# A change to a kernel

A Trainium2 kernel in Tile for eight cores. Each change is traced through the code before it is run; then its result is given, and at the end why.

## The inputs

From the reference program:

~~~python
D_MODEL = 1024
BATCH = 1
SEQ = 512
DEPTH = 1
GRID_W = 64
CTX_LEN = 256
HEAD_DIM = 64
ROPE_THETA = 10000.0
NORM_EPS = 1e-6
Q_BLOCK = 128
DIFF_HEADS = 4
DIFF_V_DIM = 2 * HEAD_DIM
DIFF_WIDTH = DIFF_HEADS * DIFF_V_DIM
GQA_Q_HEADS = 8
GQA_KV_HEADS = 2
GQA_GROUP = GQA_Q_HEADS // GQA_KV_HEADS
GQA_WIDTH = GQA_Q_HEADS * HEAD_DIM
MIX_WIDTH = DIFF_WIDTH + GQA_WIDTH
GQA_KV_WIDTH = GQA_KV_HEADS * HEAD_DIM
IN_COLS = 3 * DIFF_WIDTH + GQA_WIDTH + 2 * GQA_KV_WIDTH
_IN_SPLITS = (DIFF_WIDTH, 2 * DIFF_WIDTH, 3 * DIFF_WIDTH,
              3 * DIFF_WIDTH + GQA_WIDTH, 3 * DIFF_WIDTH + GQA_WIDTH + GQA_KV_WIDTH)
PEER_HEADS = 8
PEER_N_KEYS = 128
PEER_N_EXPERTS = PEER_N_KEYS * PEER_N_KEYS
PEER_QUERY_DIM = 256
PEER_HALF = PEER_QUERY_DIM // 2
PEER_TOPK = 16
PEER_CHUNK = 128
kernel_name = "hymba_diffattn_gqa_peer_dit"
_drawn_inputs = setup_float32
def setup_float32(seed: int = 0) -> dict:
    key = jax.random.key(0)
    ks = jax.random.split(key, 24)
    D = D_MODEL
    nrm = lambda k, shape, s: jax.random.normal(k, shape, jnp.float32) * s
    return {
        "x": nrm(ks[0], (BATCH, SEQ, D), 1.0),
        "c": nrm(ks[1], (BATCH, D), 1.0),
        "ctx": nrm(ks[2], (BATCH, CTX_LEN, D), 1.0),
        "c_ctx": nrm(ks[3], (D,), 1.0),
        "w_mod": nrm(ks[4], (DEPTH, D, 6 * D), 0.5 * D ** -0.5),
        "b_mod": nrm(ks[5], (DEPTH, 6 * D), 0.01),
        "norm1_g": 1.0 + nrm(ks[6], (DEPTH, D), 0.02),
        "norm2_g": 1.0 + nrm(ks[7], (DEPTH, D), 0.02),
        "w_in": nrm(ks[8], (DEPTH, D, IN_COLS), D ** -0.5),
        "w_out": nrm(ks[9], (DEPTH, MIX_WIDTH, D), MIX_WIDTH ** -0.5),
        "diff_lq1": nrm(ks[10], (DEPTH, HEAD_DIM), 0.1),
        "diff_lk1": nrm(ks[11], (DEPTH, HEAD_DIM), 0.1),
        "diff_lq2": nrm(ks[12], (DEPTH, HEAD_DIM), 0.1),
        "diff_lk2": nrm(ks[13], (DEPTH, HEAD_DIM), 0.1),
        "diff_subln_g": 1.0 + nrm(ks[14], (DEPTH, DIFF_V_DIM), 0.02),
        "gqa_q_norm_g": 1.0 + nrm(ks[15], (DEPTH, HEAD_DIM), 0.02),
        "gqa_k_norm_g": 1.0 + nrm(ks[16], (DEPTH, HEAD_DIM), 0.02),
        "peer_wq": nrm(ks[17], (DEPTH, D, PEER_HEADS * PEER_QUERY_DIM), D ** -0.5),
        "peer_subkeys": nrm(ks[18], (DEPTH, PEER_HEADS, 2, PEER_N_KEYS, PEER_HALF), PEER_HALF ** -0.5),
        "peer_u": nrm(ks[19], (DEPTH, PEER_N_EXPERTS, D), D ** -0.5),
        "peer_v": nrm(ks[20], (DEPTH, PEER_N_EXPERTS, D), (PEER_HEADS * PEER_TOPK) ** -0.5),
        "final_norm_g": 1.0 + nrm(ks[21], (D,), 0.02),
    }
def setup_float32(seed=0):
    import zlib
    import numpy as np
    out = dict(_drawn_inputs(seed))
    spreads = {}
    factors = {'b_mod': 5.908,
     'norm1_g': 8.0,
     'norm2_g': 8.0,
     'diff_lq1': 8.0,
     'diff_lq2': 4.989,
     'diff_subln_g': 8.0,
     'gqa_q_norm_g': 8.0,
     'gqa_k_norm_g': 8.0,
     'peer_wq': 3.715,
     'peer_subkeys': 3.704,
     'peer_u': 4.157,
     'peer_v': 3.704,
     'final_norm_g': 2.743}
    for name, (base, spread) in spreads.items():
        noise = np.random.default_rng([zlib.crc32(name.encode()), seed]).standard_normal(out[name].shape)
        drawn = base * np.exp(spread * noise) if base else spread * noise
        out[name] = __import__('jax').numpy.asarray(drawn.astype(out[name].dtype))
    for name, factor in factors.items():
        out[name] = (out[name] * factor).astype(out[name].dtype)
    return out
def setup_inputs():
    return {k: jnp.asarray(v).astype(jnp.bfloat16) for k, v in setup_float32(0).items()}
~~~

## The kernel

This version passes the check below. Parts that the changes do not touch are left out, as marked.

~~~python
import contextlib
import math
import ml_dtypes
import numpy as np
import concourse.bass as bass
from concourse import mybir
BF = mybir.dt.bfloat16
F16 = mybir.dt.float16
F32 = mybir.dt.float32
U32 = mybir.dt.uint32
I32 = mybir.dt.int32
AF = mybir.ActivationFunctionType
OP = mybir.AluOpType
AX = mybir.AxisListType
EPS = 1e-6
LIMIT = 171008
KEEP = ("x1T", "h2", "gfr", "qT", "wq")
def input_shard_spec():
    eight = ("core_a", "core_b", "hbm")
    return {
        "peer_wq": (None, None, eight),
        "peer_subkeys": (None, eight, None, None, None),
        "peer_u": (None, eight, None),
        "peer_v": (None, eight, None),
    }
# ... lines 26 to 42 left out
def kernel(tc, ins, outs):
    nc = tc.nc
    V, S, P, T, SY = nc.vector, nc.scalar, nc.gpsimd, nc.tensor, nc.sync
# ... lines 46 to 52 left out
    iota = np.tile(np.arange(128, dtype=np.float32), (128, 1))
    iota16 = np.tile(np.repeat(np.arange(16, dtype=np.float32), 16), (128, 1))
# ... lines 55 to 59 left out
    with contextlib.ExitStack() as st:
        cp = st.enter_context(tc.sbuf_pool(name="cp", bufs=1))
        fx = st.enter_context(tc.sbuf_pool(name="fx", bufs=1))
        wk = st.enter_context(tc.sbuf_pool(name="wk", bufs=2))
        ps = st.enter_context(tc.psum_pool(name="ps", bufs=1))
        def bank(shape, dt, name, tag="b"):
            return ps.tile(shape, dt, name=name, tag=tag, bufs=2)
        def bank2(name):
            return ps.tile([128, 1024], F32, name=name, tag="s2", bufs=2)
        held, freed = [], []
        def big(shape, dt, name):
            size = -(-int(np.prod(shape[1:])) * mybir.dt.size(dt) // 32) * 32
            if size <= 600 or name in KEEP:
                return fx.tile(shape, dt, name=name)
            spots = {0, LIMIT - size} | {b for _, b, _ in held} | {a - size for a, _, _ in held if a >= size}
            spots |= {e for pair in freed for e in pair}
            best = None
            for lo in spots:
                hi = lo + size
                if hi > LIMIT or any(a < hi and lo < b for a, b, _ in held):
                    continue
                age = max([n + 1 for n, (a, b) in enumerate(freed) if a < hi and lo < b], default=0)
                key = (age, lo if size > 2100 else -lo, lo)
                if best is None or key < best:
                    best = key
            assert best is not None, (name, size, sorted(held))
            lo = best[2]
            held.append((lo, lo + size, name))
            return cp.tile(shape, dt, name=name, offset=lo)
        def done(*names):
            for n in names:
                for h in [x for x in held if x[2] == n]:
                    held.remove(h)
                    freed.append(h[:2])
# ... lines 94 to 100 left out
        yr = [big([128, 1024], BF, f"yr{q}") for q in range(4)]
        shared = [mod1[:], mod2[:], oR[:], hT[0][:], hT[1][:]] + [t[:] for t in cr + Gr + pr + yr]
        cc = st.enter_context(tc.collective(replica_groups=[list(range(8))], shared_outs=shared, sems=27))
        sem = list(cc.sems)
        def send(dst, src, i, **kw):
            inc = cc.remote_dma_broadcast_einops(dst, src, remote_sem=sem[i], **kw)
            cc.wait_inc(sem[i], inc, acquire=[dst])
# ... lines 108 to 112 left out
        S.dma_start(out=rows[0:8, :], in_=ins["c"][0].rearrange("(k p) -> k p", p=128))
        S.dma_start(out=rows[8:16, :], in_=ins["c_ctx"][:].rearrange("(k p) -> k p", p=128))
        bcst_t = big([128, 1536], BF, "bcst_t")
        S.dma_start(out=bcst_t[:, 0:128], in_=bcst_d[:, 0:128])
        wm1 = big([128, 8, 256], BF, "wm1")
        SY.dma_start(out=wm1[:], in_=ins["w_mod"][0].rearrange("(k p) n -> p k n", p=128)[:, :, bass.ds(pid * 256, 256)])
        xn = [big([128, 2, 1024], BF, f"xn{i}") for i in range(3)]
        P.dma_start(out=rows[16:64, :], in_=ins["b_mod"][0].rearrange("(k p) -> k p", p=128))
        P.dma_start(out=rows[64:72, :], in_=ins["norm1_g"][0].rearrange("(k p) -> k p", p=128))
        SY.dma_start(out=xn[0][:], in_=ins["ctx"][0].rearrange("(q p) d -> p q d", p=128))
        x_src = ins["x"][0].rearrange("(q p) d -> p q d", p=128)
        SY.dma_start(out=xn[1][:, 0, :], in_=x_src[:, 0, :])
        idb = bcst_t[:, 0:128]
# ... lines 126 to 131 left out
        QL = big([128, 4, 2, 128], F16, "QL")
        P.memset(QL[:], 0.0)
        def rsqrt_mean(dst, src, n):
            S.activation(dst, src, AF.Ln, scale=1.0 / n, bias=epst[: dst.shape[0], :])
            S.activation(dst, dst, AF.Exp, scale=-0.5)
# ... lines 137 to 145 left out
        CV = big([128, 8, 2, 2], F16, "CV")
# ... lines 147 to 150 left out
        for j in range(2):
            for k in range(8):
                T.matmul(mps[:, j, :, :], lhsT=wm1[:, k, j * 128 : (j + 1) * 128], rhs=CV[:, k, :, :], start=(k == 0), stop=(k == 7))
        def keep_warm(n, rhs, lhsT):
            warm = bank([128, 512], F32, "warm", tag="s2")
            for _ in range(n):
                T.matmul(warm[:], lhsT=lhsT, rhs=rhs, start=True, stop=True)
# ... lines 158 to 162 left out
        wi = big([128, 8, 448], BF, "wi")
        w_in = ins["w_in"][0].rearrange("(k p) n -> p k n", p=128)
        V.tensor_copy(wi[:, 0, 0:1], mine1[:, 0:1])
        rope = big([128, 2, 2, 4, 64], F32, "rope")
        rope_src = rope_d[:, :].rearrange("p (g a q d) -> p g a q d", g=2, a=2, q=4)
        gqk = big([128, 2, 64], BF, "gqk")
        for lo, n, off in ((0, 64, pid * 64 + 512), (64, 64, (pid // 4) * 64 + 2048), (128, 64, pid * 64), (192, 64, pid * 64 + 1536),
                           (256, 128, (pid // 2) * 128 + 1024), (384, 64, (pid // 4) * 64 + 2176)):
            SY.dma_start(out=wi[:, :, lo : lo + n], in_=w_in[:, :, bass.ds(off, n)])
            if lo == 192:
                SY.dma_start(out=rope[:, 1], in_=rope_src[:, 1])
                SY.dma_start(out=gqk[:, 0, :], in_=ins["gqa_q_norm_g"][0].partition_broadcast(128))
                SY.dma_start(out=gqk[:, 1, :], in_=ins["gqa_k_norm_g"][0].partition_broadcast(128))
            if lo == 64:
                SY.dma_start(out=xn[1][:, 1, :], in_=x_src[:, 1, :])
                SY.dma_start(out=xn[2][:], in_=x_src[:, 2:4, :])
        idh = big([128, 128], F16, "idh")
        V.tensor_copy(idh[:], idb)
        SY.dma_start(out=rope[:, 0], in_=rope_src[:, 0])
        wm2 = big([128, 8, 512], BF, "wm2")
        for i in range(2):
            SY.dma_start(out=wm2[:, 4 * i : 4 * i + 4, :],
                         in_=ins["w_mod"][0].rearrange("(k p) n -> p k n", p=128)[:, 4 * i : 4 * i + 4, bass.ds(pid * 512 + 2048, 512)])
        SY.dma_start(out=rows[72:80, :], in_=ins["norm2_g"][0].rearrange("(k p) -> k p", p=128))
        SY.dma_start(out=rows[80:81, :], in_=ins["diff_subln_g"][:, :])
        lamv = big([128, 4, 64], BF, "lamv")
        for i, n in enumerate(("diff_lq1", "diff_lk1", "diff_lq2", "diff_lk2")):
            SY.dma_start(out=lamv[:, i, :], in_=ins[n][0].partition_broadcast(128))
        xo = big([64, 1024], BF, "xo")
        xrr = ins["x"][0].rearrange("(q r t) d -> q r t d", q=4, r=8)
        for q in range(4):
            SY.dma_start(out=xo[q * 16 : (q + 1) * 16, :], in_=xrr[q, bass.ds(pid, 1), :, :].rearrange("r t d -> (r t) d"))
        skn = big([128, 2, 128], BF, "skn")
        SY.dma_start(out=skn[:], in_=ins["peer_subkeys"][0, 0].rearrange("a n d -> n a d"))
        gfw = big([128, 128], BF, "gfw")
        for g in range(8):
            SY.dma_start(out=gfw[g * 16 : (g + 1) * 16, :], in_=ins["final_norm_g"][g * 128 : (g + 1) * 128].partition_broadcast(16))
        wo = big([128, 8, 1024], BF, "wo")
        for i in range(4):
            SY.dma_start(out=wo[:, 2 * i : 2 * i + 2, :], in_=ins["w_out"][0].rearrange("(k p) n -> p k n", p=128)[:, 2 * i : 2 * i + 2, :])
        wq = big([128, 8, 256], BF, "wq")
        SY.dma_start(out=wq[:], in_=ins["peer_wq"][0].rearrange("(k p) n -> p k n", p=128))
        cst_t = big([128, 256], F32, "cst_t")
        SY.dma_start(out=cst_t[:], in_=cst_d[:, :])
        SY.dma_start(out=bcst_t[:, 128:1536], in_=bcst_d[:, 128:1536])
        idf = cst_t[:, 0:128]
        blk8 = cst_t[:, 128:256]
        xT = big([128, 8, 768], BF, "xT")
        ss = big([128, 6], F32, "ss")
        rs = big([128, 6], F32, "rs")
        def sq(q):
            junk = wk.tile([128, 1024], BF, name="junk", bufs=1)
            S.activation(junk[:], xn[q // 2][:, q % 2, :], AF.Square, accum_out=ss[:, q : q + 1])
        def xtrans(q):
            xp = bank([128, 8, 128], BF, "xp", tag="u")
            for k in range(8):
                T.transpose(xp[:, k, :], xn[q // 2][:, q % 2, k * 128 : (k + 1) * 128], idb)
            return xp
        def xcopy(q, xp, copy):
            copy(xT[:, :, q * 128 : (q + 1) * 128], xp[:])
        def gram(dst, q):
            for k in range(8):
                xq = xT[:, k, q * 128 : (q + 1) * 128]
                T.matmul(dst, lhsT=xq, rhs=xq, start=(k == 0), stop=(k == 7))
        def diag(q, src):
            junkd = wk.tile([128, 128], BF, name="junkd", bufs=1)
            V.scalar_tensor_tensor(junkd[:], src, 1.0, idb, op0=OP.mult, op1=OP.mult, accum_out=ss[:, q : q + 1])
        def ln_mean(dst, src):
            S.activation(dst, src, AF.Ln, scale=1.0 / 1024, bias=epst[:])
        xcopy(0, xtrans(0), V.tensor_copy)
        sq(0)
        sq(1)
        xcopy(1, xtrans(1), S.copy)
        rp2 = bank([128, 72], BF, "rp2")
        T.transpose(rp2[:], rows[0:72, :], idb[0:72, 0:72])
        V.tensor_copy(cols[:, 16:72], rp2[:, 16:72])
        bm = cols[:, 16:64]
# ... lines 240 to 242 left out
        A = big([128, 8, 2], F32, "A")
        AH = big([128, 8, 2], F32, "AH")
        AL = big([128, 8, 2], F32, "AL")
        B = big([128, 8, 2], F32, "B")
        SH = big([128, 8, 2, 2], F16, "SH")
# ... lines 248 to 251 left out
        V.tensor_copy(SH[:, :, :, 0], B[:])
        V.tensor_scalar_mul(AL[:], A[:], 2097153.0)
        V.tensor_sub(SH[:, :, :, 1], B[:], SH[:, :, :, 0])
        V.tensor_sub(AH[:], AL[:], A[:])
        V.tensor_sub(AH[:], AL[:], AH[:])
        V.tensor_sub(AL[:], A[:], AH[:])
        FH = [big([128, 8, 128], F16, f"FH{i}") for i in range(3)]
        FL = [big([128, 8, 128], F16, f"FL{i}") for i in range(3)]
        FV = [big([128, 8, 192], F16, f"FV{i}") for i in range(2)]
        def fold_hi(i, c0, w, ks):
            for k in ks:
                V.tensor_scalar_mul(FH[i][:, k, :], wi[:, k, c0 : c0 + 128], AH[:, k, w : w + 1])
        def fold_act(i, c0, w, ks):
            for k in ks:
                S.activation(FL[i][:, k, :], wi[:, k, c0 : c0 + 128], AF.Copy, scale=AL[:, k, w : w + 1])
        def fold(i, c0, w):
            fold_hi(i, c0, w, range(8))
            for k in range(0, 8, 2):
                V.tensor_scalar_mul(FL[i][:, k, :], wi[:, k, c0 : c0 + 128], AL[:, k, w : w + 1])
            fold_act(i, c0, w, range(1, 8, 2))
        shp = bank([128, 4, 2, 2], F32, "shp")
        shs = big([128, 4, 2], F32, "shs")
# ... lines 274 to 276 left out
        COL = (0, 128, 256, 320)
        def shift(b0, b1):
            for b in range(b0, b1):
                for k in range(8):
                    T.matmul(shp[:, b, :, :], lhsT=wi[:, k, COL[b] : COL[b] + 128], rhs=SH[:, k, :, :], start=(k == 0), stop=(k == 7))
        def shift_evac(b0, b1):
            V.tensor_reduce(shs[:, b0:b1, :], shp[:, b0:b1, :, :], axis=AX.X, op=OP.add)
            V.tensor_copy(shx[:, 0, b0:b1, :], shs[:, b0:b1, :])
            V.tensor_sub(shx[:, 1, b0:b1, :], shs[:, b0:b1, :], shx[:, 0, b0:b1, :])
        def spread(dst, parts):
            for w, b, o in parts:
                i0 = 64 if b == 3 else 0
                for a in range(2):
                    T.matmul(dst[:, o : o + 128 - i0], lhsT=shx[:, a, b, w : w + 1].to_broadcast([128, 128]), rhs=idh[:, i0:128], start=(a == 0), stop=(a == 1))
        fold(1, 0, 1)
        xcopy(2, xp2, S.copy)
        del xp2
        keep_warm(2, xn[0][:, 0, 0:512], idb)
        shift(0, 1)
        xp3 = xtrans(3)
# ... lines 297 to 299 left out
        CT = big([128, 2, 4, 2, 64], F32, "CT")
        ST = big([128, 2, 4, 2, 64], F32, "ST")
# ... lines 302 to 308 left out
        for g in (1, 0):
# ... lines 310 to 312 left out
            P.tensor_mul(ST[:, g, :, 1, :], rope[:, g, 1, :, :], gkf[:, 1, g : g + 1, :].to_broadcast([128, 4, 64]))
        def fold_v(w, k0, k1):
            P.tensor_mul(FV[w][:, k0:k1, :], wi[:, k0:k1, 256:448], A[:, k0:k1, w].unsqueeze(2).to_broadcast([128, k1 - k0, 192]))
        done("xn0", "xn1", "xn2", "rope")
        Y = big([128, 2, 4, 2, 64], F32, "Y")
        Yc = big([128, 2, 2, 64], F32, "Yc")
        VV = big([128, 6, 192], F16, "VV")
        ssg = big([128, 10], F32, "ssg")
        rsg = big([128, 10], F32, "rsg")
        Z = big([128, 2, 4, 2, 64], F32, "Z")
        t2 = big([128, 2, 4, 2, 64], F32, "t2")
        sqc = big([128, 2, 64], F32, "sqc")
        QH = big([128, 4, 2, 2, 64], F16, "QH")
        KN = big([128, 6, 2, 2, 64], F16, "KN")
        KT = [big([128, 768], F16, f"KT{hd}") for hd in range(2)]
        QHT = [big([128, 2, 512], F16, f"QT{hd}") for hd in range(2)]
        PK, PQ, PV = [None] * 2, [None] * 2, [None] * 3
        def project(dst, q, parts):
            for n_, W_ in enumerate(parts):
                for k in range(8):
                    T.matmul(dst, lhsT=xT[:, k, q * 128 : (q + 1) * 128], rhs=W_[:, k, :],
                             start=(n_ == 0 and k == 0), stop=(n_ == len(parts) - 1 and k == 7))
        fh = lambda t: t.rearrange("p h d -> p (h d)")
        def split_k(sl, Zk, E=V):
            S.copy(KN[:, sl, :, 0, :], Zk)
            E.tensor_sub(KN[:, sl, :, 1, :], Zk, KN[:, sl, :, 0, :])
        def trans_k(lo, n, copy):
            kp = bank([128, 2, n * 128], F16, "kp", tag="u")
            for hd in range(2):
                for j in range(n):
                    T.transpose(kp[:, hd, j * 128 : (j + 1) * 128], KN[:, lo + j, hd, :, :].rearrange("p a d -> p (a d)"), idh[:])
            for hd in range(2):
                (copy or (S.copy if hd else V.tensor_copy))(KT[hd][:, lo * 128 : (lo + n) * 128], kp[:, hd, :])
        def split_q_hi(sl):
            zf = Z[:, 0, sl, :, :].rearrange("p q h d -> p (q h) d")
            qh = QH[:, sl, :, :, :].rearrange("p q h a d -> p (q h) a d")
            for a in range(2):
                S.copy(qh[:, :, a, :], zf)
        def split_q_lo(sl):
            V.tensor_sub(QL[:, sl, :, 0:64], Z[:, 0, sl, :, :], QH[:, sl, :, 0, :])
        def trans_q(a):
            qps = bank([128, 2, 2, 256], F16, "qp", tag="u" if a else "b")
            for hd in range(2):
                qp = qps[:, hd, :, :]
                for j in range(2):
                    T.transpose(qp[:, 0, j * 128 : (j + 1) * 128], QH[:, 2 * a + j, hd, :, :].rearrange("p a d -> p (a d)"), idh[:])
                    T.transpose(qp[:, 1, j * 128 : (j + 1) * 128], QL[:, 2 * a + j, hd, :], idh[:])
            return qps
        def evac_q(a, qps):
            for hd in range(2):
                (S.copy if hd else V.tensor_copy)(QHT[hd][:, :, a * 256 : (a + 1) * 256], qps[:, hd, :, :])
        def rope_views(g, j):
            sl = slice(2 * j, 2 * j + 2)
            f = lambda t: t[:, g, sl, :, :].rearrange("p q h d -> p (q h d)")
            hv = lambda t: f(t).rearrange("p (a h i) -> p a h i", h=2, i=16)
            return sl, f, hv
        sqxs = {}
        def rope_t2(g, j):
            sl, f, hv = rope_views(g, j)
            sqx = sqxs[g, j] = wk.tile([128, 2, 64], F32, name="sqx", bufs=2)
            S.activation(sqx[:], Y[:, g, sl, 1, :], AF.Square)
            V.tensor_mul(hv(t2)[:, :, 0, :], hv(Y)[:, :, 1, :], hv(ST)[:, :, 0, :])
            V.tensor_mul(hv(t2)[:, :, 1, :], hv(Y)[:, :, 0, :], hv(ST)[:, :, 1, :])
        def rope_red(g, j, o):
            V.tensor_reduce(ssg[:, o : o + 2], sqxs[g, j][:], axis=AX.X, op=OP.add)
        def rope_swap(g, j, o):
            rope_t2(g, j)
            rope_red(g, j, o)
        def rope_mul(g, j, E=V):
            sl, f, hv = rope_views(g, j)
            E.tensor_mul(f(Z), f(Y), f(CT))
        def rope_add(g, j, E=V):
            sl, f, hv = rope_views(g, j)
            E.tensor_add(f(Z), f(Z), f(t2))
        def rope_sum(g, j):
            rope_mul(g, j)
            rope_add(g, j)
        def rope_norm(g, j, o, E=V):
            Zg = Z[:, g, 2 * j : 2 * j + 2, 1, :]
            E.tensor_mul(Zg, Zg, rsg[:, o : o + 2].unsqueeze(2).to_broadcast([128, 2, 64]))
        def rs_norm(o, n):
            rsqrt_mean(rsg[:, o : o + n], ssg[:, o : o + n], 64)
        def evac(g, j):
            src, off = (PK[j], shb_k[:, 0, :]) if g else (PQ[j], shb_v[:, 0:128])
            (PK if g else PQ)[j] = None
            for i in range(2):
                q = 2 * j + i
                V.scalar_tensor_tensor(fh(Y[:, g, q, :, :]), src[:, i * 128 : (i + 1) * 128], rs[:, 2 + q : 3 + q], off, op0=OP.mult, op1=OP.add)
        def project_v(t):
            if PV[t // 2] is None:
                PV[t // 2] = bank([128, 384], F32, "pv")
            project(PV[t // 2][:, (t % 2) * 192 : (t % 2 + 1) * 192], t, (FV[1 if t < 2 else 0],))
        def evac_v(t):
            o = 320 if t < 2 else 128
            V.scalar_tensor_tensor(VV[:, t, :], PV[t // 2][:, (t % 2) * 192 : (t % 2 + 1) * 192], rs[:, t : t + 1],
                                   shb_v[:, o : o + 192], op0=OP.mult, op1=OP.add)
            if t % 2:
                PV[t // 2] = None
        def mod2_part(mps2, j):
            for k in range(8):
                T.matmul(mps2[:, j, :], lhsT=wm2[:, k, j * 128 : (j + 1) * 128], rhs=CV[:, k, :, 0], start=(k == 0), stop=(k == 7))
        shift_evac(0, 1)
        PKc = bank([128, 768], F32, "pkc", tag="s2")
        for q in range(2):
            project(PKc[:, q * 128 : (q + 1) * 128], q, (FH[1], FL[1]))
        PK[0] = bank([128, 256], F32, "pk0", tag="s2")
        sq(4)
        for q in (2, 3):
            gram(PKc[:, q * 128 + 256 : q * 128 + 384], q)
        for q in (2, 3):
            diag(q, PKc[:, q * 128 + 256 : q * 128 + 384])
        project(PK[0][:, 0:128], 2, (FH[0], FL[0]))
        sk = bank([128, 256], F32, "sk")
        spread(sk, ((0, 0, 0), (1, 0, 128)))
        rsqrt_mean(rs[:, 0:4], ss[:, 0:4], 1024)
        S.copy(shb_k[:].rearrange("p w n -> p (w n)"), sk[:])
        xp4 = xtrans(4)
        project(PK[0][:, 128:256], 3, (FH[0], FL[0]))
        xp5 = xtrans(5)
        xcopy(4, xp4, S.copy)
        for q in range(2):
            V.scalar_tensor_tensor(fh(Yc[:, q, :, :]), PKc[:, q * 128 : (q + 1) * 128], rs[:, q : q + 1], shb_k[:, 1, :], op0=OP.mult, op1=OP.add)
        evac(1, 0)
        del PKc
        S.activation(sqc[:], Yc[:, :, 1, :], AF.Square)
        xcopy(5, xp5, V.tensor_copy)
        del xp4, xp5
        shift(1, 4)
        rope_t2(1, 0)
        shift_evac(1, 4)
        rope_red(1, 0, 4)
        V.tensor_reduce(ssg[:, 6:8], sqc[:], axis=AX.X, op=OP.add)
        sq(5)
        fold_hi(2, 128, 0, range(0, 8))
        rs_norm(4, 4)
        rsqrt_mean(rs[:, 4:6], ss[:, 4:6], 1024)
        fold_act(2, 128, 0, range(0, 5))
        for k in range(5, 8):
            P.tensor_scalar_mul(FL[2][:, k, :], wi[:, k, 128:256], AL[:, k, 0:1])
        PK[1] = bank([128, 256], F32, "pk1", tag="u")
        for q in (2, 3):
            project(PK[1][:, (q - 2) * 128 : (q - 1) * 128], 2 + q, (FH[0], FL[0]))
        sv = bank([128, 512], F32, "sv")
        spread(sv, ((0, 1, 0), (0, 2, 128), (0, 3, 256), (1, 2, 320), (1, 3, 448)))
        evac(1, 1)
        rope_mul(1, 0, P)
        rope_add(1, 0, P)
        rope_norm(1, 0, 4, P)
        P.tensor_mul(Yc[:, :, 1, :], Yc[:, :, 1, :], rsg[:, 6:8].unsqueeze(2).to_broadcast([128, 2, 64]))
        P.tensor_mul(Yc[:, :, 1, :], Yc[:, :, 1, :], gkf[:, 0, 1:2, :].to_broadcast([128, 2, 64]))
        rope_t2(1, 1)
        split_k(slice(2, 4), Z[:, 1, 0:2, :, :], P)
        rope_mul(1, 1)
        rope_add(1, 1)
        rope_red(1, 1, 8)
        S.copy(shb_v[:], sv[:])
        rs_norm(8, 2)
        split_k(slice(0, 2), Yc[:], P)
        del sv, sk
        for k in range(0, 8, 2):
            fold_v(0, k, k + 2)
        PQ[0] = bank([128, 256], F32, "pq0", tag="u")
        for q in range(2):
            project(PQ[0][:, q * 128 : (q + 1) * 128], 2 + q, (FH[2], FL[2]))
        PQ[1] = bank([128, 256], F32, "pq1", tag="s2")
        for q in range(2):
            project(PQ[1][:, q * 128 : (q + 1) * 128], 4 + q, (FH[2], FL[2]))
        evac(0, 0)
        rope_norm(1, 1, 8)
        rope_t2(0, 0)
        rope_red(0, 0, 0)
        rope_mul(0, 0)
        rope_add(0, 0)
        S.copy(KN[:, 4:6, :, 0, :], Z[:, 1, 2:4, :, :])
        rs_norm(0, 2)
        rope_norm(0, 0, 0)
        split_q_hi(slice(0, 2))
        V.tensor_sub(KN[:, 4:6, :, 1, :], Z[:, 1, 2:4, :, :], KN[:, 4:6, :, 0, :])
        split_q_lo(slice(0, 2))
        trans_k(0, 4, None)
        keep_warm(2, xT[:, 0, 0:512], idb)
        trans_k(4, 2, V.tensor_copy)
        for k in range(0, 8, 2):
            fold_v(1, k, k + 2)
        qps = trans_q(0)
        evac_q(0, qps)
        del qps
        evac(0, 1)
        lam_init = 0.8 - 0.6 * math.exp(0.0)
        pre = bank([128, 896], BF, "pre")
        T.transpose(pre[:, 0:81], rows[0:81, :], idb[0:81, 0:81])
        xop = pre[:, 96:608].rearrange("p (k t) -> p k t", k=8)
        for k in range(8):
            T.transpose(xop[:, k, :], xo[:, k * 128 : (k + 1) * 128], idb[0:64, 0:64])
        for a in range(2):
            T.transpose(pre[:, 608 + a * 128 : 736 + a * 128], skn[:, a, :], idb)
        rope_t2(0, 1)
        rope_red(0, 1, 2)
        rs_norm(2, 2)
        rope_mul(0, 1)
        V.tensor_copy(cols[:, 72:81], pre[:, 72:81])
        n2 = cols[:, 72:80]
        subg = big([128, 1], F32, "subg")
        V.tensor_scalar_mul(subg[:], cols[:, 80:81], 1.0 - lam_init)
        xoT = big([128, 8, 64], BF, "xoT")
        S.copy(xoT[:].rearrange("p k t -> p (k t)"), pre[:, 96:608])
        skT = big([128, 2, 128], BF, "skT")
        S.copy(skT[:].rearrange("p a n -> p (a n)"), pre[:, 608:864])
        del pre, xop
        done("FH0", "FH1", "FH2", "FL0", "FL1", "FL2")
# ... lines 523 to 527 left out
        def score(u):
            hd, q = u % 2, u // 2
            sp = sps[u] = bank2("sp")
            for a in range(2):
                lq = QHT[hd][:, a, q * 128 : (q + 1) * 128]
                T.matmul(sp[:, 0:512], lhsT=lq, rhs=KT[hd][:, 0:512], start=(a == 0), stop=(a == 1))
                T.matmul(sp[:, 512:768], lhsT=lq, rhs=KT[hd][:, 512:768], start=(a == 0), stop=(a == 1))
        def soft(u):
            sp = sps.pop(u)
            nm = wk.tile([128, 1], F32, name="nm", bufs=4)
            V.tensor_reduce(nm[:], sp[:, 0:768], axis=AX.X, op=OP.max, negate=True)
            sm = wk.tile([128, 1], F32, name="sm", bufs=6)
            S.activation(pts[u % 4][:], sp[:, 0:768], AF.Exp, bias=nm[:], accum_out=sm[:])
            st_[u] = sm
        def ptrans(u):
            pp = pps[u] = bank([128, 768], F16, "pp", tag="u")
            for kt in range(6):
                T.transpose(pp[:, kt * 128 : (kt + 1) * 128], pts[u % 4][:, kt * 128 : (kt + 1) * 128], idh[:])
        def pcopy(u):
            (S.copy if u == 2 else V.tensor_copy)(pTs[u % 3][:], pps.pop(u)[:])
            V.reciprocal(st_[u][:], st_[u][:])
        def values(u):
            hd, q = u % 2, u // 2
            c0, c1 = (0, 128) if hd == 0 else (128, 192)
            op_ = bank([128, 128], F32, "op_")
            for kt in range(6):
                T.matmul(op_[:, 0 : c1 - c0], lhsT=pTs[u % 3][:, kt * 128 : (kt + 1) * 128], rhs=VV[:, kt, c0:c1], start=(kt == 0), stop=(kt == 5))
            S.activation(osb[:, q, c0:c1], op_[:, 0 : c1 - c0], AF.Copy, scale=st_[u][:])
        lpr = big([128, 2, 64], F32, "lpr")
        ls = big([128, 2], F32, "ls")
# ... lines 558 to 560 left out
        def lam(step):
# ... lines 562 to 569 left out
            elif step == 3:
                idw = idb.rearrange("p (r s t) -> p r s t", r=4, s=2)
                V.scalar_tensor_tensor(pick32[:].rearrange("p (r t) -> p r t", r=4), idw[:, :, 1, :], nlam[:], idw[:, :, 0, :], op0=OP.mult, op1=OP.add)
            elif step == 4:
# ... lines 574 to 584 left out
        rope_norm(0, 1, 2)
        split_q_hi(slice(2, 4))
        evac_v(4)
        evac_v(5)
        split_q_lo(slice(2, 4))
        score(2)
        ptrans(0)
# ... lines 592 to 603 left out
        for t in range(4):
            evac_v(t)
        done("xT", "wi", "FV0", "FV1")
        u_src = ins["peer_u"][0].rearrange("(i p) d -> p i d", p=128)
        uT, uns = {}, []
        def u_load(c, after=None):
            uns.append(big([128, 2, 1024], BF, f"un{c}"))
            if after is not None:
                P.tensor_copy(uns[c][:, 0, 0:1], after)
            SY.dma_start(out=uns[c][:], in_=u_src[:, c * 2 : c * 2 + 2, :])
        ups = {}
        def u_mm(i):
            up = ups[i] = bank([128, 8, 128], BF, "up", tag="u")[:]
            for k in range(8):
                T.transpose(up[:, k, :], uns[i // 2][:, i % 2, k * 128 : (k + 1) * 128], idb)
        pairs = {}
        def u_half(i):
            j = i % 2
            pair = pairs.pop(i) if j else bank([128, 2, 8, 128], BF, "up2", tag="s2")
            if not j:
                pairs[i + 1] = pair
            ups[i] = pair[:, j, :, :]
            for k in range(8):
                T.transpose(pair[:, j, k, :], uns[i // 2][:, j, k * 128 : (k + 1) * 128], idb)
        def u_pair(i):
            u_half(i)
            u_half(i + 1)
        def u_copy(i, eng):
            if i // 2 not in uT:
                uT[i // 2] = big([128, 8, 256], BF, f"uT{i // 2}")
            eng(uT[i // 2][:, :, (i % 2) * 128 : (i % 2 + 1) * 128], ups.pop(i))
            if i % 2 == 1:
                done(f"un{i // 2}")
# ... lines 637 to 661 left out
        del mps2
        u_half(2)
        u_copy(2, V.tensor_copy)
        values(6)
        values(7)
        send(oR[:], osb[:].rearrange("p q d -> p (q d)"), 2, rearrange="R (S p) f -> S (R p) f")
        done("KN", "QH", "QL", "KT0", "KT1", "QT0", "QT1", "VV", "pt0", "pt1", "pt2", "pt3", "pT0", "pT1", "pT2")
        done("CT", "ST", "Y", "Yc", "Z", "t2", "sqc", "gkf", "shb_k", "shb_v", "wm2")
        for c in range(4, 8):
            u_load(c, osb[:, 0, 0:1])
        u_mm(0)
        u_copy(0, V.tensor_copy)
        u_half(3)
        u_copy(3, S.copy)
        u_mm(1)
        u_copy(1, V.tensor_copy)
        u_mm(4)
        oRv = oR[:].rearrange("p (q d) -> p q d", q=4)
# ... lines 680 to 690 left out
        OT = big([128, 2, 4, 4, 16], F16, "OT")
# ... lines 692 to 698 left out
        iox = big([128, 128, 16], BF, "iox")
        P.tensor_copy(iox[:], bcst_t[:, 1408:1536].unsqueeze(2).to_broadcast([128, 128, 16]))
        ebase = big([128, 16], F32, "ebase")
        P.memset(ebase[:], math.e)
        xps_ = [bank([128, 4, 64], F32, "xps_") for _ in range(2)]
        def out_proj(part):
            for dt in range(8):
                for h in range(4):
                    T.matmul(xps_[dt // 4][:, dt % 4, :], lhsT=wo[:, part * 4 + h, dt * 128 : (dt + 1) * 128], rhs=OT[:, part, :, h, :],
                             start=(part == 1 and dt % 4 == 0 and h == 0), stop=(part == 0 and dt % 4 == 3 and h == 3))
        out_proj(1)
        u_half(6)
        u_copy(5, V.tensor_copy)
        rsd = big([128, 256], F32, "rsd")
        rsqrt_mean(rsd[:], dsp, 128)
        u_copy(4, S.copy)
        V.scalar_tensor_tensor(OT[:, 0, :, :, :].rearrange("p q h t -> p (q h t)"), odf, subg[:],
                               rsd[:], op0=OP.mult, op1=OP.mult)
        out_proj(0)
        del dp, odf, dsp, dps
        m2 = big([128, 32], F32, "m2")
        V.tensor_add(m2[:], mod2[:].rearrange("p r f -> p (r f)"), bm[:, 16:48])
        g1, B2, g2 = m2[:, 0:8], m2[:, 8:16], m2[:, 24:32]
        reps = big([128, 8, 16], F32, "reps")
        P.tensor_copy(reps[:], g2.unsqueeze(2).to_broadcast([128, 8, 16]))
        A2 = big([128, 8], F32, "A2")
        V.scalar_tensor_tensor(A2[:], m2[:, 16:24], 1.0, n2, op0=OP.add, op1=OP.mult)
        x1T = big([128, 8, 64], F32, "x1T")
        sq1 = big([128, 8, 64], BF, "sq1")
        xa = big([128, 8, 64], F32, "xa")
        xst = big([128, 4, 8, 16], F32, "xst")
        halves = [slice(0, 4), slice(4, 8)]
        for i, hs in enumerate(halves):
            V.tensor_mul(x1T[:, hs, :], xps_[i][:], g1[:, hs].unsqueeze(2).to_broadcast([128, 4, 64]))
            V.tensor_add(x1T[:, hs, :], x1T[:, hs, :], xoT[:, hs, :])
            S.activation(sq1[:, hs, :], x1T[:, hs, :], AF.Square)
        del xps_
        u_half(7)
        u_half(8)
        P.tensor_copy(xst[:], x1T[:].rearrange("p g (q t) -> p q g t", q=4))
        V.tensor_mul(xa[:], x1T[:], A2[:].unsqueeze(2).to_broadcast([128, 8, 64]))
        s1p = bank([128, 64], F32, "s1p")
        for k in range(8):
            T.matmul(s1p[:], lhsT=ones[:], rhs=sq1[:, k, :], start=(k == 0), stop=(k == 7))
        u_half(9)
        rs2 = big([128, 64], F32, "rs2")
        rsqrt_mean(rs2[:], s1p[:], 1024)
        h2 = big([128, 8, 64], F16, "h2")
        for i, hs in enumerate(halves):
            V.tensor_mul(xa[:, hs, :], xa[:, hs, :], rs2[:].unsqueeze(1).to_broadcast([128, 4, 64]))
            V.tensor_add(h2[:, hs, :], xa[:, hs, :], B2[:, hs].unsqueeze(2).to_broadcast([128, 4, 64]))
            send(hT[i][:], h2[:, hs, :].rearrange("p k t -> p (k t)"), (3, 24)[i], repeat="R p f -> S p R f")
        done("wo", "osb", "xoT", "OT", "sqd", "rsd", "sq1", "xa", "xo")
        act = big([128, 4, 16, 128], BF, "act")
        xpg = bank([128, 4, 128], F32, "xpg")
        for q in range(4):
            T.transpose(xpg[:, q, :], xst[:, q, :, :].rearrange("p g t -> p (g t)"), idf)
        gfp = bank([128, 128], F32, "gfp")
        T.transpose(gfp[:], reps[:].rearrange("p g t -> p (g t)"), idf)
        u_mm(10)
        u_mm(11)
        u_copy(6, S.copy)
        u_copy(7, S.copy)
        x1g = big([128, 4, 128], F32, "x1g")
        S.copy(x1g[:], xpg[:])
        u_copy(8, V.tensor_copy)
        u_pair(12)
        gfr = big([128, 128], F32, "gfr")
        S.copy(gfr[:], gfp[:])
        u_copy(9, V.tensor_copy)
        u_copy(10, S.copy)
        u_copy(11, V.tensor_copy)
        def hk(k):
            return hT[k // 4][:, :, k % 4 * 64 : (k % 4 + 1) * 64]
        qT = big([128, 2, 4, 8, 16], F16, "qT")
        qps_ = [bank([128, 8, 4, 16], F32, "qp_") for _ in range(2)]
        def queries(half):
            for a in range(2):
                for k in range(4 * half, 4 * half + 4):
                    T.matmul(qps_[a][:], lhsT=wq[:, k, a * 128 : (a + 1) * 128], rhs=hk(k), start=(k == 0), stop=(k == 7))
        queries(0)
        u_pair(14)
        for i in range(12, 16, 2):
            u_copy(i, S.copy)
            u_copy(i + 1, V.tensor_copy)
        queries(1)
        for a in range(2):
            qp_ = qps_[a]
            (S.copy if a else V.tensor_copy)(qT[:, a, :, :, :].rearrange("p q r t -> p r q t"), qp_[:])
        del qp_, qps_
        scs, tops, parts = {}, {}, {}
        def route_scores(q):
            sc = bank([128, 2, 128], F32, "sc")
            for a in range(2):
                T.matmul(sc[:, a, :], lhsT=qT[:, a, q, :, :].rearrange("p r t -> p (r t)"), rhs=skT[:, a, :], start=True, stop=True)
            scs[q] = sc
        def route_top(q):
            sc = scs[q]
            v16 = wk.tile([128, 2, 16], F32, name="v16")
            ix = wk.tile([128, 2, 16], U32, name="ix")
            w1 = wk.tile([128, 2, 128], F32, name="w1", bufs=1)
# ... lines 800 to 811 left out
        def route_pairs(q):
            v16, ix = tops[q]
            ixf = wk.tile([128, 2, 16], BF, name="ixf")
            V.tensor_copy(ixf[:], ix[:])
            cand = wk.tile([128, 16, 16], F32, name="cand")
# ... lines 817 to 819 left out
            best = wk.tile([128, 16], F32, name="best")
            pos = wk.tile([128, 16], U32, name="pos")
            w2 = wk.tile([128, 256], F32, name="w2")
# ... lines 823 to 827 left out
            ex = wk.tile([128, 16], F32, name="ex")
            zs = wk.tile([128, 1], F32, name="zs")
            V.tensor_scalar(ex[:], best[:], best[:, 0:1], None, op0=OP.subtract)
            P.tensor_tensor(ex[:], ebase[:], ex[:], op=OP.pow)
            ab = wk.tile([128, 2, 16], U32, name="ab")
            V.tensor_scalar(ab[:, 0, :], pos[:], 4, None, op0=OP.logical_shift_right)
            V.tensor_scalar(ab[:, 1, :], pos[:], 15, None, op0=OP.bitwise_and)
            abf = wk.tile([128, 2, 16], BF, name="abf")
            V.tensor_copy(abf[:], ab[:])
            ct = wk.tile([128, 3, 16], BF, name="ct")
            eq = wk.tile([128, 2, 16, 16], BF, name="eq")
# ... lines 839 to 844 left out
        def route_gate(q):
            ct, ex, zs = parts[q]
            V.tensor_reduce(zs[:], ex[:], axis=AX.X, op=OP.add)
            V.reciprocal(zs[:], zs[:])
            V.tensor_scalar_mul(ct[:, 2, :], ex[:], zs[:])
        def route_send(q):
            ct = parts[q][0]
            tp = bank([16, 3, 128], BF, "tp")
            for a in range(3):
                T.transpose(tp[:, a, :], ct[:, a, :], idb)
            cto = wk.tile([16, 3, 128], BF, name="cto", bufs=4)
            V.tensor_copy(cto[:], tp[:])
            send(cr[q][:], cto[:], 4 + q, rearrange="R k c (S t) -> S (R k) c t")
        hot = {}
        def one_hot(q):
            At = big([128, 128, 16], BF, f"At{q}")
            Bt = big([128, 128, 16], BF, f"Bt{q}")
            bc = lambda c: cr[q][:, c, :].unsqueeze(1).to_broadcast([128, 128, 16])
            V.tensor_tensor(Bt[:], iox[:], bc(1), op=OP.is_equal)
            V.tensor_tensor(At[:], iox[:], bc(0), op=OP.is_equal)
            hot[q] = At, Bt, big([128, 8, 16, 16], BF, f"Gs{q}")
        def one_hot_gate(q):
            At = hot[q][0]
            V.tensor_tensor(At[:], At[:], cr[q][:, 2, :].unsqueeze(1).to_broadcast([128, 128, 16]), op=OP.mult)
        def gates(q, part, n):
            At, Bt, Gs = hot[q]
            for g in range(part * n, part * n + n, n):
                gps = bank2("gps")[:].rearrange("p (t f) -> p t f", t=8) if n == 8 else bank([128, 4, 128], F32, "gps4", tag="u")[:]
                for t in range(n):
                    T.matmul(gps[:, t, :], lhsT=Bt[:, :, g + t], rhs=At[:, :, g + t], start=True, stop=True)
                S.copy(Gs[:, :, :, g : g + n].rearrange("p s i t -> p t (s i)"), gps)
            if part == 16 // n - 1:
                send(Gr[q][:], Gs[:].rearrange("p s i t -> p s (i t)"), 8 + q, rearrange="R p S f -> S p R f")
                done(f"At{q}", f"Bt{q}", f"Gs{q}")
# ... lines 879 to 881 left out
        def expert_mm(i, k0, k1):
            ap_ = aps[i] = aps.get(i) or bank([128, 8, 4, 16], F32, "ap_", tag="u")
            for k in range(k0, k1):
                T.matmul(ap_[:], lhsT=uT[i // 2][:, k, (i % 2) * 128 : (i % 2 + 1) * 128], rhs=hk(k), start=(k == 0), stop=(k == 7))
        def expert_act(i):
            S.activation(act[:, :, i, :].rearrange("p q (r t) -> p r q t", t=16), aps.pop(i)[:], AF.Gelu)
            if i % 2 == 0:
                t = big([128, 2, 1024], BF, f"vt{i // 2}")
                S.copy(t[:, 0, 0:1], act[:, 0, i, 0:1])
                SY.dma_start(out=t[:], in_=v_src[:, i : i + 2, :])
                vt.append(t)
            else:
                done(f"uT{i // 2}")
        Ws = {}
        def weigh(q, lo, hi):
            if lo == 0:
                Ws[q] = big([128, 16, 128], BF, f"W{q}")
            V.tensor_mul(Ws[q][:, lo:hi, :].rearrange("p i (r t) -> p i r t", t=16),
                         act[:, q, lo:hi, :].rearrange("p i (r t) -> p i r t", t=16),
                         Gr[q][:].rearrange("p r (i t) -> p i r t", t=16)[:, lo:hi])
# ... lines 902 to 944 left out
        g2d = tc.dram_tile([8, 128], F32, name="g2d")
        SY.dma_start(out=g2d[:, :], in_=gfr[0:128:16, :])
        g2row = big([128, 1024], F32, "g2row")
        SY.dma_start(out=g2row[:], in_=g2d[:, :].rearrange("g f -> (g f)").partition_broadcast(128))
        ysum = {}
        add = big([128, 4, 128], F32, "add")
        def finish_sum(q):
            ys = wk.tile([128, 1], F32, name="ys")
            ysq = wk.tile([128, 128], F32, name="ysq")
            if q < 3:
                y = wk.tile([128, 128], F32, name="y")
                V.tensor_add(add[:], pr[q][:, 0:4, :], pr[q][:, 4:8, :])
                V.tensor_add(add[:, 0:2, :], add[:, 0:2, :], add[:, 2:4, :])
                V.tensor_add(y[:], add[:, 0, :], add[:, 1, :])
                V.tensor_mul(y[:], y[:], gfr[:])
                V.tensor_add(y[:], y[:], x1g[:, q, :])
                V.scalar_tensor_tensor(ysq[:], y[:], 1.0, y[:], op0=OP.mult, op1=OP.mult, accum_out=ys[:])
                ysum[q] = y, ys
            else:
                rp_ = bank([128, 128], F32, "rp_")
                T.matmul(rp_[:], lhsT=idf, rhs=x1g[:, q, :], start=True, stop=False)
                for g in range(8):
                    T.matmul(rp_[:], lhsT=rselb[:, g, :], rhs=pr[q][:, g, :], start=False, stop=(g == 7))
                S.activation(ysq[:], rp_[:], AF.Square, accum_out=ys[:])
                yg = wk.tile([128, 128], F32, name="y")
                V.tensor_mul(yg[:], rp_[:], gfw[:])
                ysum[q] = yg, ys
        def finish_norm(q):
            y, ys = ysum[q]
            yp = bank([128, 1], F32, "yp")
            T.matmul(yp[:], lhsT=blk8, rhs=ys[:], start=True, stop=True)
            yr_s = wk.tile([128, 1], F32, name="yr_s")
            rsqrt_mean(yr_s[:], yp[:], 1024)
            yo = wk.tile([128, 128], BF, name="yo")
            if q < 3:
                V.scalar_tensor_tensor(yo[:], y[:], yr_s[:], gfw[:], op0=OP.mult, op1=OP.mult)
            else:
                S.mul(yo[:], y[:], yr_s[:])
            if q < 3:
                send(yr[q][:], yo[:], 20 + q, repeat="R (g p) f -> S (R p) (g f)", sizes={"g": 8})
                SY.dma_start(out=out[0, q * 128 : (q + 1) * 128, :], in_=yr[q][:])
            else:
                for i, e in enumerate((SY, S)):
                    part = yr[q][:, 512 * i : 512 * i + 512]
                    send(part, yo[64 * i : 64 * i + 64, :], 23 + 3 * i, repeat="R (g p) f -> S (R p) (g f)", sizes={"g": 4})
                    e.dma_start(out=out[0, q * 128 : (q + 1) * 128, 512 * i : 512 * i + 512], in_=part)
        def out_mm(q, i, c, w, dst):
            T.matmul(dst, lhsT=Ws[q][:, i, :], rhs=vt[i // 2][:, i % 2, c : c + w], start=(i == 0), stop=(i == 15))
        def out_send(c, w, src, k):
            pb = wk.tile([128, 512], BF, name="pb", bufs=4)
            V.tensor_mul(pb[:, 0:w], src, g2row[:, c : c + w])
            send(pr[3][:, c // 128 : (c + w) // 128, :].rearrange("p g f -> p (g f)"), pb[:, 0:w], k, rearrange="R (S p) f -> S (R p) f")
        for n in range(7):
            q, h = n // 2, n % 2
            vp = bank([128, 512], F32, "vp", tag="s2")
            for i in range(16):
                step = 16 * n + i
                if step == 8:
                    weigh(1, 0, 16)
                    route_pairs(3)
                    route_gate(3)
                if step == 42:
                    route_send(3)
                if step in (44, 86):
                    weigh(2 + step // 86, 0, 16)
                if step == 44:
                    one_hot(3)
                    one_hot_gate(3)
                if step in (46, 78, 104):
                    finish_sum(step // 30 - 1)
                if step in (20, 24, 28, 32):
                    gates(2, (step - 20) // 4, 4)
                if step in (64, 68, 72, 76):
                    gates(3, (step - 64) // 4, 4)
                if step in (72, 92):
                    finish_norm(step // 30 - 2)
                out_mm(q, i, h * 512, 512, vp[:])
            if q < 3:
                pb = wk.tile([128, 512], BF, name="pb", bufs=4)
                S.copy(pb[:], vp[:])
                send(pr[q][64 * h : 64 * h + 64, :, :], pb[:], 12 + n, rearrange="R (S t) (g f) -> S (g t) R f", sizes={"g": 4})
            else:
                out_send(0, 512, vp[:], 18)
        for c, w, k in ((512, 384, 19), (896, 128, 25)):
            vp = bank([128, 512], F32, "vp", tag="s2")
            for i in range(16):
                if c == 512 and i == 3:
                    finish_norm(2)
                out_mm(3, i, c, w, vp[:, 0:w])
            out_send(c, w, vp[:, 0:w], k)
        finish_sum(3)
        finish_norm(3)
        ms.__exit__(None, None, None)
~~~

## The check

Each version is built for the chip and then run in the instruction-level simulator with its race detector on. The run must end, and the outputs must be finite and agree with the reference within bounds. A version can fail by a data race, a semaphore race, a deadlock, NaN or inf, wrong values, a read of memory that it has not written, or a refusal by the build. The simulator fills memory that was never written with NaN and refuses most reads of bytes that still belong to an earlier tile. Tile gives a tile its slot at its first write; tiles of one tag take their slots in the order in which the code first writes them, while other ready work may be reordered; a deadlock over slots is found when the kernel is built.

## Change 1, to the kernel above

~~~diff
--- before.py
+++ after.py
@@ -417,6 +417,7 @@
             project(PKc[:, q * 128 : (q + 1) * 128], q, (FH[1], FL[1]))
         PK[0] = bank([128, 256], F32, "pk0", tag="s2")
         sq(4)
+        sq(5)
         for q in (2, 3):
             gram(PKc[:, q * 128 + 256 : q * 128 + 384], q)
         for q in (2, 3):
@@ -442,13 +443,11 @@
         shift_evac(1, 4)
         rope_red(1, 0, 4)
         V.tensor_reduce(ssg[:, 6:8], sqc[:], axis=AX.X, op=OP.add)
-        sq(5)
         fold_hi(2, 128, 0, range(0, 8))
+        fold_act(2, 128, 0, range(0, 5))
         rs_norm(4, 4)
         rsqrt_mean(rs[:, 4:6], ss[:, 4:6], 1024)
-        fold_act(2, 128, 0, range(0, 5))
-        for k in range(5, 8):
-            P.tensor_scalar_mul(FL[2][:, k, :], wi[:, k, 128:256], AL[:, k, 0:1])
+        fold_act(2, 128, 0, range(5, 8))
         PK[1] = bank([128, 256], F32, "pk1", tag="u")
         for q in (2, 3):
             project(PK[1][:, (q - 2) * 128 : (q - 1) * 128], 2 + q, (FH[0], FL[0]))
@@ -460,17 +459,15 @@
         rope_norm(1, 0, 4, P)
         P.tensor_mul(Yc[:, :, 1, :], Yc[:, :, 1, :], rsg[:, 6:8].unsqueeze(2).to_broadcast([128, 2, 64]))
         P.tensor_mul(Yc[:, :, 1, :], Yc[:, :, 1, :], gkf[:, 0, 1:2, :].to_broadcast([128, 2, 64]))
+        split_k(slice(2, 4), Z[:, 1, 0:2, :, :], P)
         rope_t2(1, 1)
-        split_k(slice(2, 4), Z[:, 1, 0:2, :, :], P)
         rope_mul(1, 1)
         rope_add(1, 1)
         rope_red(1, 1, 8)
         S.copy(shb_v[:], sv[:])
+        split_k(slice(0, 2), Yc[:], P)
         rs_norm(8, 2)
-        split_k(slice(0, 2), Yc[:], P)
         del sv, sk
-        for k in range(0, 8, 2):
-            fold_v(0, k, k + 2)
         PQ[0] = bank([128, 256], F32, "pq0", tag="u")
         for q in range(2):
             project(PQ[0][:, q * 128 : (q + 1) * 128], 2 + q, (FH[2], FL[2]))
@@ -478,22 +475,23 @@
         for q in range(2):
             project(PQ[1][:, q * 128 : (q + 1) * 128], 4 + q, (FH[2], FL[2]))
         evac(0, 0)
+        rope_mul(0, 0, P)
+        rope_t2(0, 0)
         rope_norm(1, 1, 8)
-        rope_t2(0, 0)
+        split_k(slice(4, 6), Z[:, 1, 2:4, :, :], P)
+        for w in range(2):
+            for k in range(0, 8 - 2 * w, 2):
+                fold_v(w, k, k + 2)
         rope_red(0, 0, 0)
-        rope_mul(0, 0)
         rope_add(0, 0)
-        S.copy(KN[:, 4:6, :, 0, :], Z[:, 1, 2:4, :, :])
         rs_norm(0, 2)
         rope_norm(0, 0, 0)
         split_q_hi(slice(0, 2))
-        V.tensor_sub(KN[:, 4:6, :, 1, :], Z[:, 1, 2:4, :, :], KN[:, 4:6, :, 0, :])
+        trans_k(0, 4, None)
         split_q_lo(slice(0, 2))
-        trans_k(0, 4, None)
-        keep_warm(2, xT[:, 0, 0:512], idb)
+        for k in range(6, 8):
+            S.activation(FV[1][:, k, :], wi[:, k, 256:448], AF.Copy, scale=A[:, k, 1:2])
         trans_k(4, 2, V.tensor_copy)
-        for k in range(0, 8, 2):
-            fold_v(1, k, k + 2)
         qps = trans_q(0)
         evac_q(0, qps)
         del qps
@@ -723,6 +721,7 @@
         P.tensor_copy(reps[:], g2.unsqueeze(2).to_broadcast([128, 8, 16]))
         A2 = big([128, 8], F32, "A2")
         V.scalar_tensor_tensor(A2[:], m2[:, 16:24], 1.0, n2, op0=OP.add, op1=OP.mult)
+        u_copy(6, V.tensor_copy)
         x1T = big([128, 8, 64], F32, "x1T")
         sq1 = big([128, 8, 64], BF, "sq1")
         xa = big([128, 8, 64], F32, "xa")
@@ -740,7 +739,9 @@
         s1p = bank([128, 64], F32, "s1p")
         for k in range(8):
             T.matmul(s1p[:], lhsT=ones[:], rhs=sq1[:, k, :], start=(k == 0), stop=(k == 7))
-        u_half(9)
+            if k == 3:
+                u_half(9)
+        u_copy(7, V.tensor_copy)
         rs2 = big([128, 64], F32, "rs2")
         rsqrt_mean(rs2[:], s1p[:], 1024)
         h2 = big([128, 8, 64], F16, "h2")
@@ -757,16 +758,15 @@
         T.transpose(gfp[:], reps[:].rearrange("p g t -> p (g t)"), idf)
         u_mm(10)
         u_mm(11)
-        u_copy(6, S.copy)
-        u_copy(7, S.copy)
+        u_copy(8, S.copy)
+        u_copy(9, S.copy)
+        u_pair(12)
         x1g = big([128, 4, 128], F32, "x1g")
         S.copy(x1g[:], xpg[:])
-        u_copy(8, V.tensor_copy)
-        u_pair(12)
+        u_pair(14)
         gfr = big([128, 128], F32, "gfr")
         S.copy(gfr[:], gfp[:])
-        u_copy(9, V.tensor_copy)
-        u_copy(10, S.copy)
+        u_copy(10, V.tensor_copy)
         u_copy(11, V.tensor_copy)
         def hk(k):
             return hT[k // 4][:, :, k % 4 * 64 : (k % 4 + 1) * 64]
@@ -777,7 +777,6 @@
                 for k in range(4 * half, 4 * half + 4):
                     T.matmul(qps_[a][:], lhsT=wq[:, k, a * 128 : (a + 1) * 128], rhs=hk(k), start=(k == 0), stop=(k == 7))
         queries(0)
-        u_pair(14)
         for i in range(12, 16, 2):
             u_copy(i, S.copy)
             u_copy(i + 1, V.tensor_copy)
@@ -982,7 +981,8 @@
                 S.mul(yo[:], y[:], yr_s[:])
             if q < 3:
                 send(yr[q][:], yo[:], 20 + q, repeat="R (g p) f -> S (R p) (g f)", sizes={"g": 8})
-                SY.dma_start(out=out[0, q * 128 : (q + 1) * 128, :], in_=yr[q][:])
+                if q < 2:
+                    SY.dma_start(out=out[0, q * 128 : (q + 1) * 128, :], in_=yr[q][:])
             else:
                 for i, e in enumerate((SY, S)):
                     part = yr[q][:, 512 * i : 512 * i + 512]
@@ -994,6 +994,7 @@
             pb = wk.tile([128, 512], BF, name="pb", bufs=4)
             V.tensor_mul(pb[:, 0:w], src, g2row[:, c : c + w])
             send(pr[3][:, c // 128 : (c + w) // 128, :].rearrange("p g f -> p (g f)"), pb[:, 0:w], k, rearrange="R (S p) f -> S (R p) f")
+            return pb
         for n in range(7):
             q, h = n // 2, n % 2
             vp = bank([128, 512], F32, "vp", tag="s2")
@@ -1031,7 +1032,10 @@
                 if c == 512 and i == 3:
                     finish_norm(2)
                 out_mm(3, i, c, w, vp[:, 0:w])
-            out_send(c, w, vp[:, 0:w], k)
+            pb = out_send(c, w, vp[:, 0:w], k)
+        late = wk.tile([1, 1], BF, name="late")
+        S.copy(late[:], pb[0:1, 0:1])
+        S.dma_start(out=out[0, 256:384, :], in_=yr[2][:])
         finish_sum(3)
         finish_norm(3)
         ms.__exit__(None, None, None)
~~~

### Trace

1. The hunks in order.
 - sq(5) moves up beside sq(4): xn2, ss column 5, the one-slot tag junk.
 - fold_act(2) now covers k 5 to 7 on ScalarE in place of GpSimd, and moves ahead of rs_norm(4, 4).
 - split_k(2:4) and split_k(0:2) move up one place; fold_v(0) is removed there.
 - rope_mul(0,0) goes to GpSimd; split_k(4:6) replaces a ScalarE copy and a VectorE subtract; both fold_v groups come later; FV[1] k 6, 7 go to ScalarE; trans_k(0, 4) precedes split_q_lo; keep_warm (tag s2) goes.
 - u_copy(6), (7), u_half(9), u_copy(8), (9), u_pair(12), (14) move, and u_copy(10) goes from ScalarE to VectorE: tags s2 and u, tiles uT3, uT4 and uT5.
 - The store of yr[2] leaves SY for ScalarE's queue at the end, behind a [1, 1] tile "late" that reads pb.

2. Does the earlier sq(5) read or write anything too soon? xn2 is loaded by `SY.dma_start(out=xn[2][:], ...)` much earlier. `done("xn0", "xn1", "xn2", "rope")` stands above sq(4) and xtrans(5) as well, so a big tile laid over xn2 must wait for those readers. Moving one reader earlier only shortens that wait. ss columns 4 and 5 are both written before `rsqrt_mean(rs[:, 4:6], ss[:, 4:6], 1024)`. Junk is one slot, written only by ScalarE in code order.

3. FL[2] coverage: range(0, 5) and range(5, 8) give k 0 to 7, each `[128, 128]`, scale `AL[:, k, 0:1]`, the same column as the removed GpSimd line. ScalarE may take a [128,1] pointer scale. project into PQ reads FL[2] afterwards. Closed by `fold_act(2, 128, 0, range(5, 8))`.

4. rs_norm(4, 4) needs ssg 4:8. `rope_red(1, 0, 4)` writes 4 and 5, and the reduce of sqc writes 6 and 7, both still above it. rs_norm(8, 2) still follows rope_red(1, 1, 8).

5. Are the K pieces complete before trans_k? split_k(2:4) follows rope_norm(1, 0, 4, P), so Z[:,1,0:2] is final. split_k(0:2) follows both Yc multiplies. split_k(4:6) follows `rope_norm(1, 1, 8)`, which writes Z[:,1,2:4,1]. In each, ScalarE copies to KN index 0 and GpSimd subtracts into index 1; all operands are SBUF, which GpSimd may touch. `trans_k(0, 4, None)` reads KN 0 to 3, `trans_k(4, 2, ...)` reads 4 and 5; all have writers above. GpSimd's instructions here keep every partition on its own core, so the stale-read case across Q7 cores in the Trainium skill's GPSIMD page does not arise, and Tile adds semaphores across engines.

6. Q for group 0: evac(0,0) fills Y[:,0,0:2]; GpSimd writes Z = Y*CT; VectorE writes t2; `rope_add(0, 0)` reads both; rs_norm(0, 2) follows rope_red(0, 0, 0). sqx is the third tile of a two-slot tag; the first was read by rope_red(1, 0, 4), so it has a slot. No value is used before it is made.

7. Does FV lose a row? w=0: range(0, 8, 2) gives k 0,2,4,6, pairs covering 0 to 7. w=1: range(0, 6, 2) gives 0,2,4, covering 0 to 5. ScalarE's `range(6, 8)` covers 6 and 7 with `A[:, k, 1:2]`, the column fold_v(1) used, over the same 256:448. The printed lines between old and new places make no project_v call, and `done("xT", "wi", "FV0", "FV1")` comes much later. All 16 rows are written.

8. PSUM in the attention part. Tag u: pk1, pq0, kp, kp. The first kp needs pk1 read by evac(1, 1), the second needs pq0 read by evac(0, 0); both reads are above. kp is 2*512*2 = 2048 bytes, one bank. Removing warm leaves tag s2 with one tile fewer, pq1 then the score tiles; pq1 is read by evac(0, 1). warm was never read, so nothing loses an input or a wait it needed.

9. The u stage: could slots deadlock? An up2 tile is 2*8*128*2 = 4096 bytes, two banks, one per half.
 - u_half(6) opens pair 6/7. u_copy(6) reads bank 0 before u_half(7) writes bank 1: ups[6] exists, and `pairs[i + 1]` still holds the pair.
 - u_half(8) and u_half(9) fill the other slot; u_copy(7) comes after u_half(7).
 - u_pair(12) needs 6 and 7 copied: both VectorE copies are now above it.
 - u_pair(14) needs 8 and 9 copied: both ScalarE copies are above it.
 TensorE thus waits on copies that stand above those pairs and read earlier transposes. Tiles 10 and 11 take tag u after u_copy(4) and (5), and their copies precede the expert tiles. Copies 12 to 15 still follow. No cycle appears.

10. u_half(9) sits after k == 3 of the s1p group. Does it clear s1p's written bits? By the Trainium skill's PSUM page a first matmul clears only the bank it writes. s1p is a tag b tile and the pair is tag s2, so the banks differ. The sum over k survives.

11. Allocator order: uT3 (8*256*2 = 4096 bytes) is now placed before `done("wo", ...)` frees 16384 bytes, with x1T and h2 elsewhere by KEEP. Could big() find no spot? Around there the larger holders are about Gr 16 KiB, pr 8, yr 8, hT 8, wo 16, un 16 to 20, uT0 to uT2 12, iox 4, and smaller ones, well under 167 KiB. Some sizes lie in omitted lines, so no exact total can be formed; nothing points to refusal. A tile over a freed spot waits for readers that precede its done call, as with un3 after u_copy(7).

12. The store of yr[2]. q 0 and 1 keep SY's store; q 3 has its own branch; q 2 gets `S.dma_start(out=out[0, 256:384, :], in_=yr[2][:])`. All 512 rows are stored once. Is the DMA ordered after the peers' writes? send(yr[2], ..., 22) ends in `cc.wait_inc(sem[i], inc, acquire=[dst])`, and the store is a later access of that dst. finish_norm(2) runs at c == 512, i == 3, before the store.

13. Could eight cores hang, with ScalarE held at that store before finish_sum(3)? Each peer's send on semaphore 22 needs its own finish_norm(2) and pr[2], filled by sends 16 and 17 of every core. Those lie above the store in the same program. No core's send 22 needs another core's q 3 work from after the store, so the wait ends.

14. late: pb on the last trip is the c == 896 tile, whose columns 0 to 127 were written by `V.tensor_mul(pb[:, 0:w], ...)`, so element [0, 0] is written. The remote send only reads pb. Fifth and later pb tiles reuse slots after their sends, and the ninth and last tile still fits. The tile adds two 32-byte slots.

15. No fault was found. The riskiest new access is ScalarE's store of yr[2], closed by the acquire on semaphore 22; next is the reshuffled s2 rotation, closed by copies 6 to 9 standing before the pairs that reuse their slots. The forecast is a pass, with some residue for allocation lines that are left out.

Verdict before the run: it passes the check (chance of passing: 88 in 100).

### Result

The version passed the check.

## Why change 1 passed

A near version failed with a data race:

~~~text
concourse.bass_interp.WorkerRaceCondition: Worker process crashed during simulation: 2 (exit code 1), 3 (exit code 1), 4 (exit code 1), 5 (exit code 1), 6 (exit code 1), 7 (exit code 1), 8 (exit code 1)
Worker 2 raised bass_rust.RaceCondition: Multi-core race on yr3_126: prior op issued by core 1, current op issued by core 0 (detected on core 1)
WRITE(yr3_126) without proper synchronization with prior op WRITE(yr3_126) which is core 1 Activation instruction #139, but this WRITE is only synchronized with core 1 Activation instructions through #138.
[cut]
~~~

From that version to this one (the hunks that bear on the fault; 6 others are left out):

~~~diff
--- before.py
+++ after.py
@@ -1036,5 +1034,6 @@
                 out_mm(3, i, c, w, vp[:, 0:w])
             pb = out_send(c, w, vp[:, 0:w], k)
-        S.copy(yr[3][0:1, 0:1], pb[0:1, 0:1])
+        late = wk.tile([1, 1], BF, name="late")
+        S.copy(late[:], pb[0:1, 0:1])
         S.dma_start(out=out[0, 256:384, :], in_=yr[2][:])
         finish_sum(3)
~~~

The place that could most easily have broken is the one-element ScalarE write that is placed ahead of the moved store of `yr[2]`. Its destination decides the case.

In this version `late = wk.tile([1, 1], BF, name="late")` is a private tile that no core sends into. `S.copy(late[:], pb[0:1, 0:1])` therefore meets no remote write.

The near version had `S.copy(yr[3][0:1, 0:1], pb[0:1, 0:1])`. `yr` is in `shared`, and `finish_norm(3)` on every core pushes pieces of `yo` into `part` of `yr[3]` on all receivers. The message shows core 0's write to `yr3_126` on core 1 ordered only through core 1's Activation instruction #138, while the prior write is #139. The message does not print #139, but the copy is the only printed ScalarE write to `yr[3]`, its row 0 lies in the rows that core 0 pushes (R = 0 in `R (g p) f -> S (R p) (g f)`), and the version without it passed. Core 0's push depends on `pr[3]`, which core 1 sent from `pb`. No line printed after the copy tells core 0, before its own push, that the copy has finished. The `cc.wait_inc` in `send` does not do so either: it makes this core's own later accesses of `dst` wait for the count, and the copy stands before it.

The rule comes from the message: a local write to bytes of a buffer that peers push into needs an order towards those peers' pushes.

The moved store reads `yr[2]`, not `yr[3]`. `cc.wait_inc(sem[i], inc, acquire=[dst])` makes that later read on this core wait for the arrivals.

On a chip. No chip run of this version is shown, and a pass in the simulator leaves that open.

The trace in hindsight. Steps 12 to 14 decided it: the store follows the acquire on semaphore 22, and `late` only receives an element of a written `pb`. Step 14 did not state that `late` is outside `shared`, which is what the near version shows to matter.

Step 11 is false in "frees 16384 bytes": that is `wo` alone. With `xoT`, `OT`, `rsd` and `sq1` at 1024 bytes each and `xa` and `xo` at 2048 each, the call frees at least 24576, `osb` and `sqd` not counted.

Step 1 is false in "both fold_v groups come later": `fold_v(0, ...)` does, but `fold_v(1, ...)` stood after `trans_k(4, 2, V.tensor_copy)` and now comes before it. Its remark that fold_act(2) moves ahead of rs_norm(4, 4) holds for k 0 to 4 only; the call for k 5 to 7 stands after `rsqrt_mean(rs[:, 4:6], ss[:, 4:6], 1024)`. Neither slip changes the outcome.

Step 11's fit and step 9's tile 5 (`u_mm(5)` is not printed) rested on left-out lines. The pass settles that space suffices and that the `s2` rotation has no deadlock over slots, and in the simulator that the ScalarE wait ends.

To carry over. When a marker write is added to delay a queue, check whether its destination is a shared buffer that peers push into, and whether anything orders those pushes after the write.
